# A change to a kernel

A Trainium2 kernel in Tile for eight cores. Each change is traced through the code before it is run; then its result is given, and at the end why.

## The inputs

From the reference program:

~~~python
D_MODEL = 1024
BATCH = 1
SEQ = 512
DEPTH = 2
DEC_BATCH = 1
DEC_SEQ = 512
PAST_LEN = 128
N_META = 16
N_MIXERS = 2
N_GDN_LAYERS = (DEPTH + 1) // 2
N_MLA_LAYERS = DEPTH // 2
NORM_EPS = 1e-6
GDN_HEADS = 8
GDN_DK = 128
GDN_DV = 256
GDN_CONV = 5
GDN_CHUNK = 64
GDN_QK_WIDTH = GDN_HEADS * GDN_DK
GDN_V_WIDTH = GDN_HEADS * GDN_DV
GDN_CONV_CH = 2 * GDN_QK_WIDTH + GDN_V_WIDTH
GDN_IN = GDN_CONV_CH + GDN_V_WIDTH + 4 * GDN_HEADS
MLA_HEADS = 16
MLA_Q_LORA = 512
MLA_KV_LORA = 256
MLA_NOPE = 128
MLA_ROPE = 64
MLA_DQK = MLA_NOPE + MLA_ROPE
MLA_DV = 128
MLA_V_WIDTH = MLA_HEADS * MLA_DV
MLA_IN = MLA_Q_LORA + MLA_KV_LORA + MLA_ROPE + MLA_V_WIDTH
ROPE_THETA = 10000.0
Q_BLOCK = 128
kernel_name = 'hybrid_gdn_mla_bidir_encoder'
_drawn_inputs = setup_float32
def setup_float32(seed: int = 0) -> dict:
    key = jax.random.key(0)
    ks = jax.random.split(key, 20)
    f32 = jnp.float32
    def nrm(k, shape, scale):
        return jax.random.normal(k, shape, f32) * scale
    def gain(k, shape):
        return 1.0 + 0.02 * jax.random.normal(k, shape, f32)
    dt = jnp.exp(jax.random.uniform(ks[6], (N_GDN_LAYERS, 2, GDN_HEADS), f32,
                                    math.log(0.001), math.log(0.1)))
    dt_bias = dt + jnp.log(-jnp.expm1(-dt))
    a_log = jnp.log(jax.random.uniform(ks[5], (N_GDN_LAYERS, 2, GDN_HEADS), f32, 1.0, 16.0))
    return {
        'x_prompt': nrm(ks[0], (BATCH, SEQ, D_MODEL), 1.0),
        'x_sample': nrm(ks[1], (DEC_BATCH, DEC_SEQ, D_MODEL), 1.0),
        'meta_tokens': nrm(ks[2], (N_META, D_MODEL), 1.0),
        'ln_g': gain(ks[3], (DEPTH, D_MODEL)),
        'gdn_w_in': nrm(ks[4], (N_GDN_LAYERS, D_MODEL, GDN_IN), D_MODEL ** -0.5),
        'gdn_conv_w': nrm(ks[7], (N_GDN_LAYERS, GDN_CONV, GDN_CONV_CH), GDN_CONV ** -0.5),
        'gdn_a_log': a_log,
        'gdn_dt_bias': dt_bias,
        'gdn_o_norm_g': gain(ks[8], (N_GDN_LAYERS, GDN_DV)),
        'gdn_w_out': nrm(ks[9], (N_GDN_LAYERS, GDN_V_WIDTH, D_MODEL), GDN_V_WIDTH ** -0.5),
        'mla_w_in': nrm(ks[10], (N_MLA_LAYERS, D_MODEL, MLA_IN), D_MODEL ** -0.5),
        'mla_q_norm_g': gain(ks[11], (N_MLA_LAYERS, MLA_Q_LORA)),
        'mla_kv_norm_g': gain(ks[12], (N_MLA_LAYERS, MLA_KV_LORA)),
        'mla_w_uq': nrm(ks[13], (N_MLA_LAYERS, MLA_Q_LORA, MLA_HEADS * MLA_DQK), MLA_Q_LORA ** -0.5),
        'mla_w_ukv': nrm(ks[14], (N_MLA_LAYERS, MLA_KV_LORA, MLA_HEADS * (MLA_NOPE + MLA_DV)), MLA_KV_LORA ** -0.5),
        'mla_qk_q_g': gain(ks[15], (N_MLA_LAYERS, MLA_DQK)),
        'mla_qk_k_g': gain(ks[16], (N_MLA_LAYERS, MLA_DQK)),
        'mla_w_out': nrm(ks[17], (N_MLA_LAYERS, MLA_V_WIDTH, D_MODEL), MLA_V_WIDTH ** -0.5),
    }
def setup_float32(seed=0):
    import zlib
    import numpy as np
    out = dict(_drawn_inputs(seed))
    spreads = {}
    factors = {'ln_g': 3.461,
     'gdn_o_norm_g': 5.683,
     'mla_q_norm_g': 8.0,
     'mla_kv_norm_g': 8.0,
     'mla_qk_q_g': 8.0,
     'mla_qk_k_g': 8.0}
    for name, (base, spread) in spreads.items():
        noise = np.random.default_rng([zlib.crc32(name.encode()), seed]).standard_normal(out[name].shape)
        drawn = base * np.exp(spread * noise) if base else spread * noise
        out[name] = __import__('jax').numpy.asarray(drawn.astype(out[name].dtype))
    for name, factor in factors.items():
        out[name] = (out[name] * factor).astype(out[name].dtype)
    return out
def setup_inputs():
    return {k: jnp.asarray(v).astype(jnp.bfloat16) for k, v in setup_float32(0).items()}
~~~

## The kernel

This version passes the check below. Parts that the changes do not touch are left out, as marked.

~~~python
import math
import numpy as np
import concourse.bass as bass
from concourse import mybir
from concourse.kernels.custom_comms import mesh
F16 = mybir.dt.float16
BF16 = mybir.dt.bfloat16
F32 = mybir.dt.float32
ACT = mybir.ActivationFunctionType
OP = mybir.AluOpType
AX = mybir.AxisListType
GROUPS = [list(range(8))]
ALL8 = ("core_a", "core_b", "hbm")
EPS = 1e-6
SLOTS = {
    "win": 0,
    "wo": 0,
    "hT0": 12288,
    "hT1": 20480,
    "wuq_b": 28672,
    "cvw": 31744,
    "gg": 31744,
    "dg": 32768,
    "wz": 32768,
    "fr0": 32768,
    "g0": 37888,
    "pre0": 37888,
    "on0": 37888,
    "mt": 39936,
    "so0": 40448,
    "fr1": 40960,
    "junk": 41984,
    "pre1": 42144,
    "xg": 44032,
    "hn0": 46080,
    "qkv0": 46400,
    "mg": 48128,
    "y2": 49152,
    "mn": 50176,
    "vtok0": 50624,
    "h20": 51200,
    "hsend0": 52224,
    "h21": 52224,
    "At0": 53184,
    "hsend1": 53248,
    "fs": 53248,
    "cvc": 54272,
    "st0": 54368,
    "stm": 54400,
    "Af00": 55744,
    "Af01": 58304,
    "Af02": 60864,
    "zs0": 63424,
    "gsc": 63424,
    "wba": 64576,
    "gsel": 65088,
    "gtmp0": 65248,
    "gtmp1": 65344,
    "gtmp2": 65440,
    "wmi": 65536,
    "gtmp3": 65536,
    "qkn0": 65536,
    "gtmp4": 65632,
    "onehot": 65728,
    "alog": 65760,
    "dtb": 65792,
    "na": 65824,
    "wkv_b": 67648,
    "hmT": 69696,
    "Uc0": 71744,
    "ktok0": 73664,
    "kbg00": 74944,
    "kbg01": 76224,
    "kk0": 77504,
    "qkv1": 78848,
    "PT": 78848,
    "lnq": 83072,
    "vrow": 87296,
    "S16_00": 87296,
    "so1": 87296,
    "cr0": 89088,
    "S16_01": 89856,
    "vn00": 92416,
    "kd00": 94976,
    "pmeta": 96256,
    "At1": 96480,
    "cr1": 96480,
    "Af10": 99040,
    "qkn1": 101600,
    "Dc0": 101600,
    "dec00": 102880,
    "xT": 103872,
    "dec01": 103904,
    "eg00": 104928,
    "eg01": 105952,
    "T640": 106976,
    "vtok1": 108096,
    "lnr": 108096,
    "ktok1": 110656,
    "X640": 110656,
    "Dt0": 111680,
    "c16": 112320,
    "Af11": 116512,
    "ze": 116512,
    "Af12": 119072,
    "prob": 120608,
    "zs1": 121632,
    "wuq": 123776,
    "X320": 126848,
    "S16_10": 126848,
    "qn0": 126848,
    "S16_11": 129408,
    "qn1": 129920,
    "vn01": 131968,
    "on1": 131968,
    "sqq": 132992,
    "vn10": 134528,
    "v160": 136064,
    "vn11": 137088,
    "v161": 138624,
    "kbg10": 139648,
    "ec": 140928,
    "rope": 141184,
    "sq": 143296,
    "h11": 143296,
    "rrq": 145408,
    "krz0": 145408,
    "ysend0": 147520,
    "kd01": 149632,
    "ysend1": 149632,
    "krz1": 149632,
    "yr0": 151744,
    "atn00": 153856,
    "yr1": 153856,
    "atn01": 155136,
    "h10": 155968,
    "Tf00": 156416,
    "Tf01": 157696,
    "hg": 158080,
    "qg00": 158976,
    "Uc1": 160192,
    "kn0": 160192,
    "kbg11": 162112,
    "kn1": 162304,
    "kd10": 163392,
    "sqk": 164416,
    "kd11": 164672,
    "kk1": 165952,
    "kg": 166528,
    "atn10": 167232,
    "atn11": 168512,
    "rr": 168640,
    "Tf10": 169792,
    "ckv": 170752,
    "Tf11": 171072,
    "X321": 172352,
    "x": 172864,
    "mo": 174912,
    "wkv": 176960,
    "wT00": 179008,
    "zr0": 179008,
    "wT01": 180288,
    "zr1": 181056,
    "wT10": 181568,
    "wT11": 182848,
    "z20": 183104,
    "Dc1": 184128,
    "z21": 185152,
    "qg01": 185408,
    "qg10": 186464,
    "osend0": 187200,
    "qg11": 187520,
    "dec10": 188576,
    "osend1": 189248,
    "dec11": 189600,
    "Dt1": 190624,
    "orc0": 191296,
    "orc1": 193344,
    "hn10": 195392,
    "eg10": 196448,
    "hn11": 196448,
    "sqh": 197504,
    "rs2": 198560,
    "eg11": 199616,
    "kpe": 199616,
    "T641": 200640,
    "sqp": 200672,
    "X641": 201664,
    "kr": 201728,
    "junk2": 202688,
    "kr2": 202784,
    "beta": 203200,
    "gl": 203296,
    "g16": 203392,
    "decm": 203456,
# ... lines 196 to 206 left out
    "vc": 209984,
    "c32": 210080,
    "rq0": 210144,
    "rq1": 210208,
}
def input_shard_spec():
    return {
        "x_prompt": (None, ALL8, None),
        "x_sample": (None, ALL8, None),
        "gdn_a_log": (None, None, ALL8),
        "gdn_dt_bias": (None, None, ALL8),
        "mla_w_uq": (None, None, ALL8),
        "mla_w_ukv": (None, None, ALL8),
    }
class Lazy:
    def __init__(self, make):
        self.make, self.made = make, {}
    def __getitem__(self, i):
        if i not in self.made:
            self.made[i] = self.make(i)
        return self.made[i]
def _const16():
# ... lines 229 to 240 left out
        ring = (t[:, None] // m == t[None, :] // m) & (t[:, None] // w != t[None, :] // w)
# ... lines 242 to 244 left out
    c["identc"] = np.tile(np.eye(32), (4, 1))
# ... lines 246 to 266 left out
def _rope_tables():
    pos = np.concatenate([16 + np.arange(512).reshape(8, 64), np.arange(16).reshape(8, 2)], 1).reshape(-1).astype(np.float32)
    inv = (10000.0 ** (-np.arange(0, 64, 2, dtype=np.float32) / 64)).astype(np.float32)
    ang = pos[None, :] * inv[:, None]
    cos = np.tile(np.cos(ang), (4, 1))
    sin = np.tile(np.sin(ang), (4, 1))
    return np.concatenate([cos, sin], 1).astype(np.float16)
def _const32():
    c = np.zeros((128, 16), np.float32)
    c[:, 0] = EPS
    c[:, 1] = math.log(128.0 ** -0.5)
    c[:, 2] = math.log(192.0 ** -0.5)
    c[:, 3] = 1.0
    c[:, 4:12] = 1.0
    c[:16, 12] = 1.0
    return c
def kernel(tc, ins, outs):
    from contextlib import ExitStack
    with ExitStack() as st:
        _build(tc, ins, outs, st)
def _build(tc, ins, outs, st):
    nc = tc.nc
    V, S, P, T = nc.vector, nc.scalar, nc.gpsimd, nc.tensor
# ... lines 290 to 292 left out
    def sb(name, shape, dt=F16, bufs=None, tag=None):
        return pool.tile(shape, dt, name=name, tag=tag or name, bufs=bufs or 1, offset=SLOTS[tag or name])
    def ps1(name, shape, dt=F32, b=0):
        if b == "w":
            return pp.tile(shape, dt, name=name, tag="w", bufs=2, offset=12288)
        return pp.tile(shape, dt, name=name, tag=f"g{b}", bufs=4, offset=8192 * b)
    nosync = mybir.DependencyInfo(mybir.DependencyClass.NoSync, mybir.DependencyReason.DATA)
    epoch = {"load": None, "users": []}
    def table(name):
        load = S.preload_act_table_set(name)
        for u in epoch["users"]:
            tc.add_manual_dep(load.ins, u.ins.name, nosync, reason="table order")
        epoch["load"], epoch["users"] = load, []
    marks = {}
    def act(out, in_, f, **kw):
        ins = marks["act"] = S.activation(out=out, in_=in_, func=f, **kw)
        if f in (ACT.Silu, ACT.Exp, ACT.Ln):
            tc.add_manual_dep(ins.ins, epoch["load"].ins.name, nosync, reason="table order")
            epoch["users"].append(ins)
        return ins
    pe = {"last": None, "after": None}
    def behind(ins, prev):
        tc.add_manual_dep(ins.ins, prev.ins.name, nosync, reason="engine order")
        return ins
    def mm(out, l, r, start=True, stop=True):
        pe["last"] = T.matmul(out, l, r, start=start, stop=stop)
        if pe["after"] is not None:
            tc.add_manual_dep(pe["last"].ins, pe["after"].ins.name, nosync, reason="engine order")
        return pe["last"]
    def tt(out, a, b, op=OP.mult, eng=None):
        return (eng or V).tensor_tensor(out, a, b, op)
    def ts(out, a, s, eng=None):
        if eng is P:
            return P.tensor_scalar(out, a, s, 1.0, OP.mult, OP.mult)
        return V.tensor_scalar(out, a, s, None, OP.mult)
    def stt(out, a, s, b, op0=OP.mult, op1=OP.mult):
        return V.scalar_tensor_tensor(out, a, s, b, op0, op1)
    LNEXP, SILU = "natural_log_exp_and_others", "silu_and_others"
# ... lines 331 to 336 left out
    c32d = nc.inline_tensor(_const32(), name="own_c32")
    c32 = sb("c32", [128, 16], F32)
    adma(out=c32[:], in_=c32d[:, :])
    c16n, coff = _const16()
    c16d = nc.inline_tensor(c16n, name="own_c16")
    c16 = sb("c16", [128, c16n.shape[1]], F16)
    dma(out=c16[:, 0:128], in_=c16d[:, 0:128])
    def K(name, r=slice(0, 128), c=None):
        o, w = coff[name]
        if c is None:
            return c16[r, o:o + w]
        return c16[r, o + c.start:o + c.stop]
    mt = sb("mt", [16, 1024], BF16)
    dma(out=mt[:], in_=ins["meta_tokens"][:, :])
    eps = c32[:, 0:1]
    ident = K("ident")
    ident_b = sb("ident_b", [128, 128], BF16)
# ... lines 354 to 374 left out
    def late_loads():
        def dma(**kw):
            return behind(nc.sync.dma_start(**kw), lead)
        nc.sync.dma_start(out=win[:, :, 256:512], in_=wsrc[:, bass.ds(pid * 256 + 2048, 256)].rearrange("(k p) c -> p k c", p=128))
        lead = nc.sync.dma_start(out=win[:, :, 512:768], in_=wsrc[:, bass.ds(pid * 256 + 4096, 256)].rearrange("(k p) c -> p k c", p=128))
# ... lines 380 to 399 left out
    def load_wmi():
        wmi = sb("wmi", [128, 8, 832], BF16)
        for i in range(2):
            dma(out=wmi[:, 4 * i:4 * i + 4, :], in_=wmsrc[:, 4 * i:4 * i + 4, 0:832])
        return wmi
    table("natural_log_exp_and_others")
    junk = sb("junk", [128, 1024], BF16)
    st0 = sb("st0", [128, 4], F32)
    xg = sb("xg", [128, 1024], F16)
    act(junk[:], x[:], ACT.Square, accum_out=st0[:, 0:1])
    tt(xg[:], x[:], g0[:])
    act(st0[:, 1:2], st0[:, 0:1], ACT.Ln, scale=1.0 / 1024, bias=eps)
    act(st0[:, 2:3], st0[:, 1:2], ACT.Exp, scale=-0.5)
    hn0 = sb("hn0", [128, 1024], F16)
    ts(hn0[:], xg[:], st0[:, 2:3])
# ... lines 415 to 428 left out
    tt(mg[:], mt[:], g0[0:16, :])
    act(stm[:, 1:2], stm[:, 0:1], ACT.Ln, scale=1.0 / 1024, bias=eps[0:16])
    act(stm[:, 2:3], stm[:, 1:2], ACT.Exp, scale=-0.5)
    mn = sb("mn", [16, 1024], F16)
    ts(mn[:], mg[:], stm[:, 2:3])
# ... lines 434 to 447 left out
    for i in range(20):
        tap = ts(dg[:, i, :], ident, cvc[:, i // 5, i % 5:i % 5 + 1], eng=P if i % 2 else V)
        if i % 2:
            tc.add_manual_dep(tap.ins, gate.ins.name, nosync, reason="engine order")
# ... lines 452 to 459 left out
    def residual_rows():
        pt = ps1("initc", [128, 8, 128], BF16)
        for k in range(8):
            T.transpose(pt[:, k, :], x[:, 128 * k:128 * k + 128], ident_b[:])
        for b in range(2):
            (S.copy if b else V.tensor_copy)(xT[:, :, b, 0:64], pt[:].rearrange("p k (b t) -> p k b t", b=2)[:, :, b])
        pt = ps1("initd", [128, 8, 2], BF16)
        for k in range(8):
            T.transpose(pt[:, k, :], mo[:, 128 * k:128 * k + 128], ident_b[0:2, 0:2])
        for b in range(2):
            V.tensor_copy(xT[:, :, b, 64:66], pt[:])
    def vectors():
        pt = ps1("inite", [128, 20], BF16)
        T.transpose(pt[:], vrow[:], ident_b[0:20, 0:20])
        V.tensor_copy(vc[:], pt[:])
        for k in range(4):
            wq3 = wuq_b[:, k, :].rearrange("p (h c) -> p h c", h=2)
            ts(wuq[:, k, 0:256].rearrange("p (h c) -> p h c", h=2), wq3[:, :, 0:128], vc[:, 8 + k:9 + k], eng=P)
            ts(wuq[:, k, 256:384].rearrange("p (h c) -> p h c", h=2), wq3[:, :, 128:192], vc[:, 8 + k:9 + k], eng=P)
        for k in range(2):
            ts(wkv[:, k, :], wkv_b[:, k, :], vc[:, 12 + k:13 + k], eng=P)
        ts(rotq[:], K("rot"), vc[:, 17:18], eng=P)
        ts(rotk[:], K("rot"), vc[:, 19:20], eng=P)
# ... lines 483 to 485 left out
    def proj_meta(b, lo, hi):
        pm = ps1("pjma", [128, 6, 16])
        for m in range(lo, hi):
            for k in range(8):
                mm(pm[:, m, :], win[:, k, 128 * m:128 * m + 128], hmT[:, k, 0:16], k == 0, k == 7)
        V.tensor_copy(pmeta[:, lo:hi, :], pm[:, lo:hi, :])
    def proj_qkv(b, ms=(0, 1, 2, 3)):
        if ms[0] == 0:
            P.memset(pre[b][:, :, 0:2], 0.0)
            P.memset(pre[b][:, :, 530:532], 0.0)
        V.tensor_copy(pre[b][:, ms[0]:ms[-1] + 1, 2:18], pmeta[:, ms[0]:ms[-1] + 1, :])
        project(b, ms)
    def proj_z(b):
        table(SILU)
        act(zs[b][:, :, 512:528], pmeta[:, 4:6, :], ACT.Silu)
        project(b, (4, 5))
    def project(b, ms):
        for m in ms:
# ... lines 504 to 512 left out
            else:
                act(zs[b][:, m - 4, 0:512], pm[:], ACT.Silu)
    def zscale(b):
        for m in range(2):
            ts(zs[b][:, m, :], zs[b][:, m, :], vc[:, 14 + m:15 + m])
# ... lines 518 to 525 left out
    def gates():
        for u in (4, 5, 6, 7):
            gate_rows(u)
        finish_gates()
    gps = []
    def gate_rows(u):
        if not gps:
            gps.append(ps1("gata", [128, 9, 32], b=1))
        pb = gps[0]
        for u in (u,):
            for k in range(8):
                if u < 8:
                    for i in range(2):
                        mm(pb[64 * i:64 * i + 64, u, :], hTv[u // 4][:, 2 * (u % 4) + i, k, :], wba[:, k, :],
                           k == 0, k == 7)
                else:
                    mm(pb[:, u, :], hmT[:, k, :], wba[:, k, :], k == 0, k == 7)
    def finish_gates():
# ... lines 544 to 546 left out
        V.tensor_reduce(gsel[:].rearrange("p u a -> p (u a)"), gsc[:].rearrange("p u (a h) -> p (u a) h", h=8),
                        AX.X, OP.add)
        act(gt_[0][:], gsel[:, :, 0:2], ACT.Exp, scale=-1.0)
        V.tensor_scalar(gt_[1][:], gt_[0][:], 1.0, None, OP.add)
        V.reciprocal(beta[:], gt_[1][:])
        tt(gt_[2][:], gsel[:, :, 2:4], dtb[:].unsqueeze(1).to_broadcast([128, 9, 2]), OP.add)
        act(gt_[0][:], gt_[2][:], ACT.Abs)
        act(gt_[1][:], gt_[0][:], ACT.Exp, scale=-1.0)
        act(gt_[3][:], gt_[1][:], ACT.Ln, bias=c32[:, 3:4])
        stt(gt_[4][:], gt_[2][:], 0.0, gt_[3][:], OP.max, OP.add)
        act(na[:], alog[:], ACT.Exp)
        V.tensor_scalar(na[:], na[:], -1.0, None, OP.mult)
        tt(gt_[0][:], gt_[4][:], na[:].unsqueeze(1).to_broadcast([128, 9, 2]))
        tt(gl[:], gt_[0][:].rearrange("p u d -> p d u"), c32[:, 4:13].unsqueeze(1).to_broadcast([128, 2, 9]))
        V.tensor_copy(g16[:], gl[:])
        pc = ps1("gatb", [128, 2, 3, 9], b=1)
        for d, mats in enumerate((("le", "gt", "ones"), ("ge", "lt", "ones"))):
            for i, nm in enumerate(mats):
                mm(pc[:, d, i, :], K(nm), g16[:, d, :])
        act(ec[:], pc[:], ACT.Exp)
    decm = sb("decm", [16, 2, 16], F16)
    egm = sb("egm", [128, 2, 16], F16)
    DM = (("gt", "le", "negf"), ("lt", "ge", "negb"))
    def gsplit(d, u, rows):
        g = sb("gg", [128, 128], F16, bufs=4, tag="gg")
        ts(g[0:rows, 0:rows], K(DM[d][0], slice(0, rows), slice(0, rows)), gl[0:rows, d, u:u + 1], eng=V if u % 2 else P)
        return g
    def meta_decay():
        pd = ps1("mdca", [128, 64], b=1)
        s16 = slice(0, 16)
        for d in range(2):
            g = gsplit(d, 8, 16)
            mm(pd[0:16, 16 * d:16 * d + 16], K("ident", s16, s16), K(DM[d][2], s16, s16), True, False)
            mm(pd[0:16, 16 * d:16 * d + 16], g[0:16, 0:16], K(DM[d][1], s16, s16), False, True)
        act(decm[:], pd[0:16, 0:32].rearrange("p (d j) -> p d j", d=2), ACT.Exp)
        pe = ps1("mdcb", [128, 2, 16], b=1)
        for d in range(2):
            mm(pe[:, d, :], g16[:, d, 8:9].to_broadcast([128, 128]), K(DM[d][1])[:, 0:16])
        act(egm[:], pe[:], ACT.Exp)
    qkv = Lazy(lambda b: sb(f"qkv{b}", [128, 4, 528]))
    qkn = Lazy(lambda b: sb(f"qkn{b}", [128, 2, 528]))
# ... lines 588 to 599 left out
    def conv(b):
        pcm = ps1("convm", [128, 4, 16], b=b)
        for m in range(4):
            pc = ps1("conva", [128, 512], b=b)
            for j in range(5):
                mm(pc[:], dg[:, 5 * m + j, :], pre[b][:, m, 16 + j:528 + j], j == 0, j == 4)
                mm(pcm[:, m, :], dg[:, 5 * m + j, :], pre[b][:, m, j:16 + j], j == 0, j == 4)
            act(qkv[b][:, m, 0:512], pc[:], ACT.Silu)
        act(qkv[b][:, :, 512:528], pcm[:], ACT.Silu)
    def unit_of(b, c):
        return 4 * b + c if c < 4 else 8
    egs = Lazy(lambda b: Lazy(lambda d: sb(f"eg{b}{d}", [128, 512])))
    def decays(b):
        for d in range(2):
            pd = ps1("preph", [128, 4, 128], b=1)
            for c in range(4):
                g = gsplit(d, unit_of(b, c), 128)
                mm(pd[:, c, :], ident, K(DM[d][2]), True, False)
                mm(pd[:, c, :], g[:], K(DM[d][1]), False, True)
            act(dec[b][d][:], pd[:], ACT.Exp)
            pe = ps1("prepi", [128, 4, 128], b=1)
            for c in range(4):
                mm(pe[:, c, :], g16[:, d, unit_of(b, c):unit_of(b, c) + 1].to_broadcast([128, 128]), K(DM[d][1]))
            eg = egs[b][d]
            act(eg[:], pe[:].rearrange("p c j -> p (c j)"), ACT.Exp)
    def masks(b):
        lo, _ = coff["lvl"]
# ... lines 627 to 638 left out
    def unit_norm(b, i, g):
# ... lines 640 to 646 left out
        rr = sb("rrq", [128, 528], F16, bufs=2, tag="rrq")
        act(ln[:, 0:512], pr[:], ACT.Ln, bias=eps)
        act(ln[:, 512:528], prm[:], ACT.Ln, bias=eps)
        if i == 0:
            act(rr[:], ln[:], ACT.Exp, scale=-0.5, bias=c32[:, 1:2])
        else:
            act(rr[:], ln[:], ACT.Exp, scale=-0.5)
        tt(qkn[b][:, i, :], qkv[b][:, i, :], rr[:])
    def prep_keys(b):
# ... lines 656 to 658 left out
        for c in range(4):
            cs = slice(128 * c, 128 * c + 128)
            mm(pkk[:, c, :], kn[:, cs], kn[:, cs])
        pmm = ps1("prepg", [128, 16], b=b)
# ... lines 663 to 671 left out
    def prep_rest(b):
# ... lines 673 to 697 left out
        for c in range(4):
            cs = slice(128 * c, 128 * c + 128)
            mm(pkq[:, c, :], kn[:, cs], qn[:, cs])
        pmm = ps1("preph", [128, 16], b=g)
# ... lines 702 to 708 left out
    Q = [slice(32 * q, 32 * q + 32) for q in range(4)]
    def inverse(b, filler=lambda: None, merge=lambda: None):
        A = [Af[b][n][:].rearrange("p d c j -> p (d c) j") for n in range(3)]
        idc = K("identc")
        def comp_u():
            return sb("Uc", [128, 10, 32], F16, bufs=3, tag=f"Uc{b}")
        def comp_d():
            return sb("Dc", [128, 10, 32], F16, bufs=2, tag=f"Dc{b}")
        def blocks(out, in_):
            for q in range(4):
                (S.copy if q % 2 else V.tensor_copy)(out[Q[q], :, Q[q]], in_[Q[q], :, :])
        def turned(full):
            px = ps1("inva", [128, 10, 32], b=b)
            for u in range(10):
                mm(px[:, u, :], full(u), idc)
            return px
        def evac(out, in_):
            S.copy(out[:, 0:5, :], in_[:, 0:5, :])
            V.tensor_copy(out[:, 5:10, :], in_[:, 5:10, :])
        def stage(Au, Dc, Dt):
# ... lines 729 to 734 left out
            U = Dt
            for _ in range(3):
# ... lines 737 to 741 left out
                U = comp_u()
# ... lines 743 to 745 left out
        Dc = comp_d()
        tt(Dc[:], px[:], idc.unsqueeze(1).to_broadcast([128, 10, 32]), OP.add)
        Dt = sb(f"Dt{b}", [128, 10, 32])
        px = ps1("invd", [128, 10, 32], b=b)
# ... lines 750 to 753 left out
        U = stage(A[1], Dc, Dt)
# ... lines 755 to 762 left out
        for d in range(2):
            F = Tf[b][d]
# ... lines 765 to 776 left out
        X = sb("X32", [128, 4, 32], F16, bufs=2, tag=f"X32{b}")
        S.mul(X[:], px[:], -1.0)
        merge()
        py = ps1("inversef", [128, 4, 32], b=b)
# ... lines 781 to 795 left out
        for d, prs in enumerate((((0, 1), (2, 3)), ((1, 0), (3, 2)))):
            F = Tf[b][d]
            for j, i in prs:
                V.tensor_copy(F[Q[j], 0:4, Q[i]], pyt[Q[j], :, :])
        lo64, hi64 = slice(0, 64), slice(64, 128)
        merge()
        px = ps1("inverseh", [128, 4, 64], b=b)
# ... lines 803 to 805 left out
        X = sb("X64", [128, 4, 64], F16, bufs=2, tag=f"X64{b}")
# ... lines 807 to 814 left out
    def solve_tail(b):
        pe["after"] = None
        for d in range(2):
            pw = ps1("inversej", [128, 4, 128], b=b)
            for c in range(4):
                mm(pw[:, c, :], kbg[b][d][:, c, :], Tf[b][d][:, c, :])
            S.mul(wT[b][d][:, 0:4, :], pw[:], -1.0)
            if d == 1:
                pw = ps1("inversek", [128, 16], b=b)
                mm(pw[:], kbg[b][d][0:16, 4, :], Tf[b][d][0:16, 4, 0:16])
                S.mul(wT[b][d][:, 4, 0:16], pw[:], -1.0)
    S16 = Lazy(lambda b: Lazy(lambda d: sb(f"S16_{b}{d}", [128, 5, 256])))
    vn = Lazy(lambda b: Lazy(lambda d: sb(f"vn{b}{d}", [128, 5, 256])))
    ORD = ((4, 0, 1, 2, 3), (3, 2, 1, 0, 4))
    def chain(b, filler=lambda n: None):
        fills = iter((2, 2, 1, 0, 2, 2, 2, 1))
        for s in range(5):
            for d in range(2):
# ... lines 833 to 835 left out
                if s:
                    filler(next(fills))
                pv = ps1("chaina", [128, 256], b=b)
                mm(pv[0:r, :], Tf[b][d][0:r, c, 0:r], vtok[b][0:r, c, :], True, s == 0)
                if s:
                    mm(pv[0:r, :], wT[b][d][:, c, 0:r], S16[b][d][:, s, :], False, True)
                if d == 0:
                    act(vn[b][d][0:r, c, :], pv[0:r, :], ACT.Identity, scale=beta[0:r, u, d:d + 1])
                else:
                    ts(vn[b][d][0:r, c, :], pv[0:r, :], beta[0:r, u, d:d + 1])
                if s < 4:
                    pu = ps1("chainb", [128, 256], b=b)
                    mm(pu[:], kd[b][d][0:r, c, :], vn[b][d][0:r, c, :])
                    if s == 0:
                        V.tensor_copy(S16[b][d][:, 1, :], pu[:])
                    else:
                        stt(S16[b][d][:, s + 1, :], S16[b][d][:, s, :], ec[:, d, 2, u:u + 1], pu[:], OP.mult, OP.add)
    ysend = Lazy(lambda b: sb(f"ysend{b}", [128, 8, 132]))
    yr = Lazy(lambda b: sb(f"yr{b}", [128, 8, 132]))
    def gout(b):
        junk2 = sb("junk2", [128, 256], BF16, bufs=1, tag="junk2")
        on = sb("on", [128, 5, 256], F16, bufs=1, tag=f"on{b}")
        so = sb("so", [128, 3, 5], F32, bufs=1, tag=f"so{b}")
        V.memset(so[:, 0, :], 1.0)
        pos = {}
        for c in (1, 2, 0, 3, 4):
            r = 128 if c < 4 else 16
            cs = slice(128 * c, 128 * c + r)
            g = c // 2
            if g not in pos:
                pos[g] = ps1("gouta", [128, 2, 256], b=b)
            po = pos[g][:, c % 2, :]
            ops = []
            for d in range(2):
                ops.append((atn[b][d][0:r, c, 0:r], vn[b][d][0:r, c, :]))
                s = ORD[d].index(c)
                if s:
                    ops.append((qg[b][d][:, cs], S16[b][d][:, s, :]))
            for i, (l, rr) in enumerate(ops):
                mm(po[0:r, :], l, rr, i == 0, i == len(ops) - 1)
            act(junk2[0:r, :], po[0:r, :], ACT.Square, accum_out=so[0:r, 0, c:c + 1])
            yield
        act(so[:, 1, :], so[:, 0, :], ACT.Ln, scale=1.0 / 256, bias=eps)
        act(so[:, 2, :], so[:, 1, :], ACT.Exp, scale=-0.5)
        for c in range(5):
            r = 128 if c < 4 else 16
            po = pos[c // 2][0:r, c % 2, :]
            if c % 2:
                act(on[0:r, c, :], po, ACT.Identity, scale=so[0:r, 2, c:c + 1])
            else:
                ts(on[0:r, c, :], po, so[0:r, 2, c:c + 1])
        pt = ps1("goutb", [128, 2, 512], F16, b=b)
        for c in range(4):
            for h in range(2):
                T.transpose(pt[:, h, 128 * c:128 * c + 128], on[:, c, 128 * h:128 * h + 128], ident)
        ptm = ps1("goutc", [128, 2, 16], F16, b=b)
        for h in range(2):
            T.transpose(ptm[:, h, :], on[0:16, 4, 128 * h:128 * h + 128], ident[0:16, 0:16])
        ysv = ysend[b][:].rearrange("p s (h t) -> p h s t", h=2)
        for h in range(2):
            tt(ysv[:, h, :, 0:64], pt[:, h, :].rearrange("p (s t) -> p s t", s=8),
               zs[b][:, h, 0:512].rearrange("p (s t) -> p s t", s=8))
            tt(ysv[:, h, :, 64:66], ptm[:, h, :].rearrange("p (s t) -> p s t", s=8),
               zs[b][:, h, 512:528].rearrange("p (s t) -> p s t", s=8))
        mesh.tile_mesh_alltoall_device(tc, yr[b][:], ysend[b][:], replica_groups=GROUPS, stream=b)
    h1 = Lazy(lambda b: sb(f"h1{b}", [128, 8, 66], F32))
    hn1 = Lazy(lambda b: sb(f"hn1{b}", [128, 8, 66]))
    csend = Lazy(lambda b: sb(f"csend{b}", [128, 7, 66]))
    cr = Lazy(lambda b: sb(f"cr{b}", [128, 8, 462]))
    zr = Lazy(lambda b: sb(f"zr{b}", [128, 16, 64]))
    z2 = Lazy(lambda b: sb(f"z2{b}", [128, 16, 64]))
    def own_out(b, wo1):
        for hf in range(2):
            po = ps1("owna", [128, 4, 66], b="w" if b else 0)
            for m in range(4):
                mc = 128 * (4 * hf + m)
                for kk in range(16):
                    mm(po[:, m, :], wo1[:, kk, mc:mc + 128], yr[b][:, kk // 2, 66 * (kk % 2):66 * (kk % 2) + 66],
                       kk == 0, kk == 15)
                if m == 3:
                    tt(h1[b][:, 4 * hf:4 * hf + 4, :], po[:], xT[:, 4 * hf:4 * hf + 4, b, :], OP.add)
                yield
    def own_rest(b, wmi):
        sq = sb("sqh", [128, 8, 66], BF16, bufs=1, tag="sqh")
        act(sq[:], h1[b][:], ACT.Square)
        pr = ps1("ownb", [128, 66], b="w" if b else 0)
        for k in range(8):
            mm(pr[:], K("ones"), sq[:, k, :], k == 0, k == 7)
        yield
        r = sb("rs1", [128, 2, 66], F32, bufs=1, tag="rs1")
        act(r[:, 0, :], pr[:], ACT.Ln, scale=1.0 / 1024, bias=eps)
        act(r[:, 1, :], r[:, 0, :], ACT.Exp, scale=-0.5)
        hg = sb("hg", [128, 8, 66], F32, bufs=1, tag="hg")
        tt(hg[:], h1[b][:], vc[:, 0:8].unsqueeze(2).to_broadcast([128, 8, 66]))
        marks["hn1", b] = tt(hn1[b][:], hg[:], r[:, 1, :].unsqueeze(1).to_broadcast([128, 8, 66]))
        pc = ps1("ownc", [128, 7, 66], b="w" if b else 0)
        for m in range(6):
            for k in range(8):
                mm(pc[:, m, :], wmi[:, k, 128 * m:128 * m + 128], hn1[b][:, k, :], k == 0, k == 7)
            yield
        for i in range(2):
            for k in range(8):
                mm(pc[64 * i:64 * i + 64, 6, :], wmi[:, k, 768:832], hn1[b][:, k, :], k == 0, k == 7)
        marks["ownc", b] = pe["last"]
        yield
        sc = sb("sqc", [128, 6, 66], BF16, bufs=1, tag="sqc")
        act(sc[:], pc[:, 0:6, :], ACT.Square)
        pr = ps1("ownd", [128, 2, 66], b="w" if b else 0)
        for k in range(4):
            mm(pr[:, 0, :], K("ones"), sc[:, k, :], k == 0, k == 3)
        for k in range(2):
            mm(pr[:, 1, :], K("ones"), sc[:, 4 + k, :], k == 0, k == 1)
        yield
        r2 = sb("rs2", [128, 2, 2, 66], F32, bufs=1, tag="rs2")
        act(r2[:, 0, 0, :], pr[:, 0, :], ACT.Ln, scale=1.0 / 512, bias=eps)
        act(r2[:, 0, 1, :], pr[:, 1, :], ACT.Ln, scale=1.0 / 256, bias=eps)
        act(r2[:, 1], r2[:, 0], ACT.Exp, scale=-0.5)
        tt(csend[b][:, 0:4, :], pc[:, 0:4, :], r2[:, 1, 0, :].unsqueeze(1).to_broadcast([128, 4, 66]))
        tt(csend[b][:, 4:6, :], pc[:, 4:6, :], r2[:, 1, 1, :].unsqueeze(1).to_broadcast([128, 2, 66]))
        V.tensor_copy(csend[b][:, 6, :], pc[:, 6, :])
        mesh.tile_mesh_allgather_device(
            tc, cr[b][:], csend[b][:].rearrange("p k t -> p (k t)"), "R p f -> S p R f", replica_groups=GROUPS, stream=b)
    def zgate(b, wz):
        for g in range(2):
            pz = ps1("zgatea", [128, 8, 64], b="w" if b or g else 0)
            for m in range(8):
                if m == 4:
                    yield
                mc = 128 * (8 * g + m)
                for k in range(8):
                    mm(pz[:, m, :], wz[:, k, mc:mc + 128], hn1[b][:, k, 0:64], k == 0, k == 7)
            gs = slice(8 * g, 8 * g + 8)
            V.tensor_scalar(zr[b][:, gs, :], pz[:], -60.0, None, OP.max)
            yield
    def zfinish(b):
        for g in range(2):
            gs = slice(8 * g, 8 * g + 8)
            ze = sb("ze", [128, 8, 64], F32, bufs=2, tag="ze")
            prev = marks["act"]
            behind(act(ze[:], zr[b][:, gs, :], ACT.Exp, scale=-1.0), prev)
            act(ze[:], ze[:], ACT.Ln, bias=c32[:, 3:4])
            act(z2[b][:, gs, :], ze[:], ACT.Exp, scale=-1.0)
            tt(z2[b][:, gs, :], z2[b][:, gs, :], zr[b][:, gs, :])
    def load_wo1():
        wo1 = sb("wo1", [128, 16, 1024], BF16, tag="wo")
        src = ins["gdn_w_out"][0].rearrange("(k p) c -> p k c", p=128)
        for i in range(4):
            dma(out=wo1[:, 4 * i:4 * i + 4, :], in_=src[:, 4 * i:4 * i + 4, :])
        return wo1
    def load_wz():
        wz = sb("wz", [128, 8, 2048], BF16)
        for i in range(4):
            dma(out=wz[:, 2 * i:2 * i + 2, :], in_=wmsrc[:, 2 * i:2 * i + 2, 832:2880])
        return wz
    def load_wo2():
        wo2 = sb("wo2", [128, 16, 1024], BF16, tag="wo")
        V.tensor_copy(wo2[0:1, 0:16:4, 0:1], cr[1][0:1, 0:4, 0:1])
        src = ins["mla_w_out"][0].rearrange("(k p) c -> p k c", p=128)
        for i in range(4):
            dma(out=wo2[:, 4 * i:4 * i + 4, :], in_=src[:, 4 * i:4 * i + 4, :])
        return wo2
    krz = Lazy(lambda b: Lazy(lambda h: sb(f"krz{h}", [128, 528], bufs=2, tag=f"krz{h}")))
    osend = Lazy(lambda b: sb(f"osend{b}", [128, 2, 8, 64]))
    orc = Lazy(lambda b: sb(f"orc{b}", [128, 2, 8, 64]))
    kn = Lazy(lambda b: sb(f"kn{b}", [128, 2, 528]))
    v16 = Lazy(lambda b: sb(f"v16{b}", [128, 5, 256]))
    qn = Lazy(lambda b: sb(f"qn{b}", [128, 3, 512]))
    rq = Lazy(lambda b: sb(f"rq{b}", [128, 2, 4, 2], F32))
    def gathered(b):
        return cr[b][:].rearrange("p r (k t) -> p r k t", k=7)
    def keys(b):
        g = "w" if b else 0
        P.memset(krz[b][0][64:128, :], 0.0)
        P.memset(krz[b][1][0:64, :], 0.0)
        crv = gathered(b)
        halves = [(slice(264 * i, 264 * i + 264), slice(4 * i, 4 * i + 4)) for i in range(2)]
        kpe = sb("kpe", [128, 528], F16, bufs=1, tag="kpe")
        cp = V.tensor_copy(kpe[:].rearrange("p (r t) -> p r t", r=8), crv[:, :, 6, :])
        if b:
            marks["wo2"] = load_wo2()
        sqp = sb("sqp", [128, 528], BF16, bufs=1, tag="sqp")
        tt(sqp[:], kpe[:], kpe[:])
        sqk = sb("sqk", [128, 2, 528], BF16, bufs=1, tag="sqk")
        kg = sb("kg", [128, 2, 528], F16, bufs=1, tag="kg")
        for h in range(2):
            for cs, rs in halves:
                pk = ps1("keysa", [128, 264], b=g)
                for k in range(2):
                    mm(pk[:].rearrange("p (r t) -> p r t", r=4), wkv[:, k, 256 * h:256 * h + 128], crv[:, rs, 4 + k, :],
                       k == 0, k == 1)
                act(sqk[:, h, cs], pk[:], ACT.Square)
                act(kg[:, h, cs], pk[:], ACT.Identity, scale=vc[:, 18:19])
        marks["keysa", b] = pe["last"]
        yield
        kr = sb("kr", [128, 528], F16, bufs=1, tag="kr")
        kr2 = sb("kr2", [128, 528], F16, bufs=1, tag="kr2")
        stt(kr[:], kpe[:], vc[:, 19:20], cos)
        for cs, rs in halves:
            prot = ps1("keysb", [128, 264], b=g)
            mm(prot[:], rotk[:], kpe[:, cs])
            tt(kr2[:, cs], prot[:], sin[:, cs])
        tt(kr[:], kr[:], kr2[:], OP.add)
        yield
        ln = sb("lnr", [128, 2, 528], F32, bufs=1, tag="lnr")
        rr = sb("rr", [128, 2, 528], F16, bufs=1, tag="rr")
        for h in range(2):
            for cs, rs in halves:
                pr = ps1("keysc", [128, 264], b=g)
                mm(pr[:], K("ones"), sqk[:, h, cs], True, False)
                mm(pr[:], K("selk"), sqp[:, cs], False, True)
                act(ln[:, h, cs], pr[:], ACT.Ln, scale=1.0 / 192, bias=eps)
            act(rr[:, h, :], ln[:, h, :], ACT.Exp, scale=-0.5)
            tt(kn[b][:, h, :], kg[:, h, :], rr[:, h, :])
            hs = slice(64 * h, 64 * h + 64)
            tt(krz[b][h][hs, :], kr[hs, :], rr[hs, h, :])
            yield
    def queries(b):
        g = "w" if b else 0
        crv = gathered(b)
        qv = [a[:].rearrange("p (r t) -> p r t", r=8)[:, :, 0:64] for a in (cos, sin)]
        sqq = []
        for m in (0, 2, 1):
            pq = ps1("qrya", [128, 512], b=g)
            for k in range(4):
                mm(pq[:].rearrange("p (r t) -> p r t", r=8), wuq[:, k, 128 * m:128 * m + 128], crv[:, :, k, 0:64],
                   k == 0, k == 3)
            s = sb("sqq", [128, 512], BF16, bufs=3, tag="sqq")
            act(s[:], pq[:], ACT.Square)
            sqq.append((m, s))
            q = qn[b][:, m, :]
            if m < 2:
                act(q, pq[:], ACT.Identity, scale=vc[:, 16:17])
            else:
                qr = sb("qr", [128, 512], F16, bufs=1, tag="qr")
                S.copy(qr[:], pq[:])
                yield
                pr = ps1("qryb", [128, 512], b=g)
                mm(pr[:], rotq[:], qr[:])
                q2 = sb("q2", [128, 512], F16, bufs=1, tag="q2")
                q3, r3 = (a.rearrange("p (r t) -> p r t", r=8) for a in (q, qr[:]))
                stt(q3, r3, vc[:, 17:18], qv[0])
                tt(q2[:].rearrange("p (r t) -> p r t", r=8), pr[:].rearrange("p (r t) -> p r t", r=8), qv[1])
                tt(q, q, q2[:], OP.add)
            yield
        pss = ps1("qryc", [128, 4, 2], b=g)
        for t in range(4):
            for n, (i, s) in enumerate(sqq):
                mm(pss[:, t, :], s[:, 128 * t:128 * t + 128], K("hsel", c=slice(2 * i, 2 * i + 2)), n == 0, n == 2)
        act(rq[b][:, 0], pss[:], ACT.Ln, scale=1.0 / 192, bias=eps)
        act(rq[b][:, 1], rq[b][:, 0], ACT.Exp, scale=-0.5, bias=c32[:, 2:3])
        yield
    def values(b):
        g = "w" if b else 0
        ckv = sb("ckv", [128, 2, 528], F16, bufs=1, tag="ckv")
        for k in range(2):
            cp = V.tensor_copy(ckv[:, k, :].rearrange("p (r t) -> p r t", r=8), gathered(b)[:, :, 4 + k, :])
        wv = wkv[:].rearrange("p k (h c) -> p k h c", h=2)
        for c in range(5):
            r = 128 if c < 4 else 16
            pv = ps1("vala", [128, 2, 128], b=g)
            for k in range(2):
                mm(pv[0:r], ckv[:, k, 128 * c:128 * c + r], wv[:, k, :, 128:256], k == 0, k == 1)
            (S.copy if c % 2 or b == 0 else V.tensor_copy)(v16[b][0:r, c, :], pv[0:r].rearrange("p h c -> p (h c)"))
        yield
    def scores(b, h):
        PT = sb("PT", [128, 5, 512], F16, bufs=2, tag="PT")
        sm = sb("sm", [128, 4, 4], F32, bufs=2, tag="sm")
        for t in range(4):
            yield
            qs = slice(128 * t, 128 * t + 128)
            pS = pp.tile([128, 528], F32, name="scorea", tag="sc", bufs=2, offset=0)
            cuts = (slice(0, 512), slice(512, 528))
            for s in cuts:
                mm(pS[:, s], qn[b][:, h, qs], kn[b][:, h, s], True, False)
            for s in cuts:
                mm(pS[:, s], qn[b][:, 2, qs], krz[b][h][:, s], False, True)
            V.tensor_reduce(sm[:, t, 0:1], pS[:], AX.X, OP.max)
            V.tensor_scalar(sm[:, t, 1:2], sm[:, t, 0:1], rq[b][:, 1, t, h:h + 1], -1.0, OP.mult, OP.mult)
            pr = sb("prob", [128, 528], F16, bufs=3, tag="prob")
            act(pr[:], pS[:], ACT.Exp, scale=rq[b][:, 1, t, h:h + 1], bias=sm[:, t, 1:2], accum_out=sm[:, t, 2:3])
            V.reciprocal(sm[:, t, 3:4], sm[:, t, 2:3])
            ts(pr[:], pr[:], sm[:, t, 3:4])
            pT = pp.tile([128, 5, 128], F16, name="scoreb", tag="pt", bufs=2, offset=8192)
            for c in range(4):
                T.transpose(pT[:, c, :], pr[:, 128 * c:128 * c + 128], ident)
            T.transpose(pT[0:16, 4, :], pr[:, 512:528], ident)
            (S.copy if t % 2 else V.tensor_copy)(PT[:, 0:4, qs], pT[:, 0:4, :])
            S.copy(PT[0:16, 4, qs], pT[0:16, 4, :])
        yield
        po = pp.tile([128, 512], F32, name="scorec", tag="pt", bufs=2, offset=8192)
        for c in range(5):
            r = 128 if c < 4 else 16
            mm(po[:], v16[b][0:r, c, 128 * h:128 * h + 128], PT[0:r, c, :], c == 0, c == 4)
        S.copy(osend[b][:, h], po[:].rearrange("p (s t) -> p s t", s=8))
        mesh.tile_mesh_alltoall_device(tc, orc[b][:, h], osend[b][:, h], replica_groups=GROUPS, stream=(b, h))
    fr = Lazy(lambda b: sb(f"fr{b}", [128, 2, 8, 256], BF16))
    h2 = Lazy(lambda b: sb(f"h2{b}", [128, 8, 64], BF16))
    def final(b, h, wo2):
        y2 = sb("y2", [128, 8, 64], F16, bufs=2, tag="y2")
        tt(y2[:], orc[b][:, h], z2[b][:].rearrange("p (r h) t -> p h r t", h=2)[:, h])
        ov = outs[b][0].rearrange("(r t) c -> t r c", t=64)
        for hf in range(2):
            ms = slice(4 * hf, 4 * hf + 4)
            po = ps1("finala", [128, 4, 64], b="w")
            for m in range(4):
                mc = 128 * (4 * hf + m)
                for r in range(8):
                    mm(po[:, m, :], wo2[:, 2 * r + h, mc:mc + 128], y2[:, r, :], r == 0, r == 7)
            if h == 0:
                tt(h1[b][:, ms, 0:64], po[:], h1[b][:, ms, 0:64], OP.add)
                yield
                continue
            tt(h2[b][:, ms, :], po[:], h1[b][:, ms, 0:64], OP.add)
            pf = ps1("finalb", [128, 256], BF16, b="w")
            for m in range(4):
                T.transpose(pf[64 * (m // 2):64 * (m // 2) + 64, 128 * (m % 2):128 * (m % 2) + 128],
                            h2[b][:, 4 * hf + m, :], ident_b[:])
            fs = sb("fs", [128, 256], BF16, bufs=2, tag="fs")
            V.tensor_copy(fs[:], pf[:])
            mesh.tile_mesh_allgather_device(
                tc, fr[b][:, hf], fs[:], "R p f -> S p R f", replica_groups=GROUPS, stream=(b, hf))
            for j in range(2):
                co = 512 * hf + 256 * j
                (dma if j else adma)(out=ov[:, :, co:co + 256], in_=fr[b][64 * j:64 * j + 64, hf])
            yield
    proj_meta(0, 0, 2)
    for u in (8, 0, 1, 2, 3):
        gate_rows(u)
    proj_qkv(0, (0, 1))
    gates()
    proj_meta(0, 2, 6)
    proj_qkv(0, (2, 3))
    meta_decay()
    decays(0)
    masks(0)
    decays(1)
    proj_z(0)
    conv(0)
    vectors()
    zscale(0)
    table(LNEXP)
    def run(gen):
        for _ in gen:
            pass
    prep_keys(0)
    proj_qkv(1, (0, 1))
    run(inverse(0))
    prep_rest(0)
    masks(1)
    proj_qkv(1, (2, 3))
    proj_z(1)
    conv(1)
    zscale(1)
    table(LNEXP)
    prep_keys(1)
    solve_tail(0)
    residual_rows()
    queue = [None]
    def filler(n=1):
        if n:
            pe["after"] = None
            for _ in range(n):
                next(queue[0], None)
            pe["after"] = pe["last"]
    def merge():
        if queue[1] is None:
            pe["after"] = None
            run(queue[0])
            queue[1] = True
            prep_rest(1)
            queue[0] = own_all(0)
        filler()
    def own_all(b):
        yield from own_out(b, wo1)
        yield from own_rest(b, wmi)
    wmi = load_wmi()
    wo1 = load_wo1()
    inv = inverse(1, filler, merge)
    next(inv)
    chain(0)
    queue = [gout(0), None]
    run(inv)
    pe["after"] = None
    wz = load_wz()
    solve_tail(1)
    chain(1, filler)
    pe["after"] = None
    run(queue[0])
    def then(gen):
        next(gen, None)
        pe["after"] = pe["last"]
    run(gout(1))
    zg = zgate(0, wz)
    next(zg)
    next(zg)
    ks, qs = keys(0), queries(0)
    for gen in (ks, ks, qs):
        next(gen)
    own = own_out(1, wo1)
    for i in range(8):
        pe["after"] = None
        then(own)
        if i in (2, 4):
            next(ks if i == 2 else qs)
    next(qs)
    pe["after"] = None
    rest = own_rest(1, wmi)
    then(rest)
    next(qs)
    pe["after"] = None
    for _ in range(8):
        next(rest)
    pe["after"] = pe["last"]
    next(qs)
    first = scores(0, 0)
    next(first)
    next(first)
    pe["after"] = None
    run(rest)
    pe["after"] = pe["last"]
    next(ks)
    next(first)
    run(values(0))
    next(first)
    next(zg)
    next(zg)
    pe["after"] = None
    ks, qs, vs = keys(1), queries(1), values(1)
    next(ks)
    wo2 = marks["wo2"]
    pe["after"] = marks["keysa", 1]
    next(first)
    next(ks)
    run(first)
    second = scores(0, 1)
    next(second)
    for gens in ((qs,), (ks, qs, qs), (ks, qs), (qs, vs)):
        next(second)
        for gen in gens:
            next(gen)
    run(second)
    pe["after"] = None
    third = scores(1, 0)
    next(third)
    zfinish(0)
    zg = zgate(1, wz)
    for _ in range(4):
        then(third)
        next(zg)
    fin = final(0, 0, wo2)
    then(fin)
    run(fin)
    run(third)
    fourth = scores(1, 1)
    next(fourth)
    next(fourth)
    zfinish(1)
    pe["after"] = None
    run(final(0, 1, wo2))
    then(fourth)
    run(fourth)
    pe["after"] = pe["last"]
    run(final(1, 0, wo2))
    pe["after"] = pe["last"]
    run(final(1, 1, wo2))
~~~

## The check

Each version is built for the chip and then run in the instruction-level simulator with its race detector on. The run must end, and the outputs must be finite and agree with the reference within bounds. A version can fail by a data race, a semaphore race, a deadlock, NaN or inf, wrong values, a read of memory that it has not written, or a refusal by the build. The simulator fills memory that was never written with NaN and refuses most reads of bytes that still belong to an earlier tile. Tile gives a tile its slot at its first write; tiles of one tag take their slots in the order in which the code first writes them, while other ready work may be reordered; a deadlock over slots is found when the kernel is built. The race detector takes semaphore waits and drains, with what follows from them, as order. Queue order serves between TensorE's matmuls and transposes, except in the row-tile case below; on another engine it does not order a compute instruction's write after an earlier compute instruction's read, whatever the distance. It also counts as data races, when nothing orders them, two engines on one PSUM bank and 32-partition quadrant, reads included; two matmuls from different row tiles of one tiling mode into one bank and quadrant; and two Pool instructions in which different Q7 cores both read or both write the same 16 partitions, the cores being counted from each operand's start partition. A wait on an engine's compute instruction covers its earlier compute instructions. Most reads of SBUF or PSUM bytes last written under another tensor's name are refused, padding included.

## Change 1, to the kernel above

~~~diff
--- before.py
+++ after.py
@@ -965,17 +965,19 @@
                 for k in range(8):
                     mm(pz[:, m, :], wz[:, k, mc:mc + 128], hn1[b][:, k, 0:64], k == 0, k == 7)
             gs = slice(8 * g, 8 * g + 8)
-            V.tensor_scalar(zr[b][:, gs, :], pz[:], -60.0, None, OP.max)
+            if b:
+                V.tensor_copy(zr[b][:, gs, :], pz[:])
+            else:
+                V.tensor_scalar(zr[b][:, gs, :], pz[:], -60.0, None, OP.max)
             yield
-    def zfinish(b):
-        for g in range(2):
-            gs = slice(8 * g, 8 * g + 8)
-            ze = sb("ze", [128, 8, 64], F32, bufs=2, tag="ze")
-            prev = marks["act"]
-            behind(act(ze[:], zr[b][:, gs, :], ACT.Exp, scale=-1.0), prev)
-            act(ze[:], ze[:], ACT.Ln, bias=c32[:, 3:4])
-            act(z2[b][:, gs, :], ze[:], ACT.Exp, scale=-1.0)
-            tt(z2[b][:, gs, :], z2[b][:, gs, :], zr[b][:, gs, :])
+    def zfinish(g):
+        gs = slice(8 * g, 8 * g + 8)
+        ze = sb("ze", [128, 8, 64], F32, bufs=2, tag="ze")
+        prev = marks["act"]
+        behind(act(ze[:], zr[0][:, gs, :], ACT.Exp, scale=-1.0), prev)
+        act(ze[:], ze[:], ACT.Ln, bias=c32[:, 3:4])
+        act(z2[0][:, gs, :], ze[:], ACT.Exp, scale=-1.0)
+        tt(z2[0][:, gs, :], z2[0][:, gs, :], zr[0][:, gs, :])
     def load_wo1():
         wo1 = sb("wo1", [128, 16, 1024], BF16, tag="wo")
         src = ins["gdn_w_out"][0].rearrange("(k p) c -> p k c", p=128)
@@ -1242,6 +1244,7 @@
     rest = own_rest(1, wmi)
     then(rest)
     next(qs)
+    zfinish(0)
     pe["after"] = None
     for _ in range(8):
         next(rest)
@@ -1256,7 +1259,6 @@
     next(ks)
     next(first)
     run(values(0))
-    next(first)
     next(zg)
     next(zg)
     pe["after"] = None
@@ -1265,6 +1267,7 @@
     wo2 = marks["wo2"]
     pe["after"] = marks["keysa", 1]
     next(first)
+    zfinish(1)
     next(ks)
     run(first)
     second = scores(0, 1)
@@ -1276,23 +1279,34 @@
     run(second)
     pe["after"] = None
     third = scores(1, 0)
+    fin = final(0, 0, wo2)
     next(third)
-    zfinish(0)
-    zg = zgate(1, wz)
-    for _ in range(4):
-        then(third)
-        next(zg)
-    fin = final(0, 0, wo2)
+    then(third)
+    then(third)
+    then(fin)
+    then(third)
     then(fin)
     run(fin)
     run(third)
     fourth = scores(1, 1)
     next(fourth)
-    next(fourth)
-    zfinish(1)
-    pe["after"] = None
-    run(final(0, 1, wo2))
     then(fourth)
+    fin = final(0, 1, wo2)
+    then(fin)
+    then(fourth)
+    then(fin)
+    run(fin)
+    zg = zgate(1, wz)
+    next(zg)
+    then(zg)
+    then(fourth)
+    next(zg)
+    then(zg)
+    then(fourth)
+    table(SILU)
+    for g in range(2):
+        gs = slice(8 * g, 8 * g + 8)
+        act(z2[1][:, gs, :], zr[1][:, gs, :], ACT.Silu)
     run(fourth)
     pe["after"] = pe["last"]
     run(final(1, 0, wo2))
~~~

### Trace

1. The diff, hunk by hunk.
 - `zgate`: for b=1 the evacuation becomes `V.tensor_copy(zr[b][:, gs, :], pz[:])` without the clamp at -60. It touches a tag "w" PSUM bank and `zr1`.
 - `zfinish(g)`: now one half of batch 0. It touches `ze`, `zr0`, `z20`.
 - `zfinish(0)` moves up, after `then(rest); next(qs)`.
 - One `next(first)` is removed after `run(values(0))`.
 - `zfinish(1)` comes after the `next(first)` that follows `keys(1)`'s first step.
 - The tail: `final(0, 0, wo2)` now starts inside `third`, `final(0, 1, wo2)` inside `fourth`, and `zgate(1, wz)` comes after both. Then `table(SILU)` and two Silu activations write `z21`. It touches tags sc, pt and w, SBUF `wz`, `y2`, `fr0`, `fs`, `h20`, and the `pe["after"]` chain. One `pe["after"] = None` is removed.

2. `zgate` without the clamp. The clamp protected `Exp(-z)` in `zfinish`. Batch 1 now uses `ACT.Silu` directly, so no large exponential is formed. The copy reads fp32 PSUM and writes F16 SBUF on VectorE, which may read PSUM. It closes.

3. Does `zfinish(0)` read a written half? `zg = zgate(0, wz)` gets two `next` calls earlier. Trip one runs m=0..3 and stops at `if m == 4: yield`. Trip two runs m=4..7, writes `zr[0][:, 0:8, :]` and yields. `zfinish(0)` reads 0:8, so it is written. Two more `next(zg)` write 8:16 before `zfinish(1)`, which reads 8:16. Both halves of `z20` are written before `final(0, ...)` reads them. Closed.

4. Slots of the moved `zfinish`. `ze` is 8*64*4 = 2048 bytes, two buffers, 116512 to 120608; it overlaps `Af11` and `Af12`, which belong to batch 1's inverse. `run(inv)` is earlier. `z20` is 183104 to 185152; it overlaps `wT11` (182848 to 184128) and `Dc1`. `wT11` is read in `chain(1, filler)`, earlier than the new place. No later user of those older tiles is printed. Closed.

5. The removed `next(first)`. `scores` yields at t=0, 1, 2, 3 before each body, then once before `po`. The nexts of `first` are now: to yield t0; body 0; body 1 (after `next(ks)`); body 2 (after `pe["after"] = marks["keysa", 1]`). `run(first)` then does body 3, the last yield and `po`. All is drained. `values(0)` still comes before `po`. Closed.

6. Table order at the end. `fourth` is stepped: `next` to yield t0; `then` body 0; `then` body 1 after the first `then(fin)`; `then` body 2 after zgate's first half; `then` body 3 after its second half. So all its Exp activations come before `table(SILU)`, and `table` makes the load follow every recorded user. After it come `run(fourth)`, with `S.copy` only, and `final(1, ...)`, which has no activation. Each Silu depends on the new load. `zr[1]` is full: `next`, `then`, `next`, `then` on `zg` complete both halves. Silu gives z times sigmoid(z), the same function as before. Closed.

7. PSUM tag "w" at offset 12288, two banks of 2 KiB. `final(0, 1)` runs to its end before `zgate(1)` starts, and each `pz` is evacuated by its `tensor_copy`. sc covers banks 0 to 3 and pt banks 4 and 5, so w (banks 6 and 7) is apart from them. Closed.

8. SBUF of the tail: is anything that `final(0, 0)` writes placed over a tile that `zgate(1, wz)` still reads?
 - `wz = sb("wz", [128, 8, 2048], BF16)`: 8*2048*2 = 32768 bytes per partition from `"wz": 32768`, so 32768 to 65536.
 - `"y2": 49152`: 8*64*2 = 1024 bytes, two buffers, 49152 to 51200. Inside `wz`.
 - `"fr0": 32768`: 2*8*256*2 = 8192 bytes, 32768 to 40960. Inside `wz`.
 - `"h20": 51200` to 52224 and `"fs": 53248` to 54272. Inside `wz`.
 Before the change, `for _ in range(4): then(third); next(zg)` traced all of `zgate(1, wz)` ahead of `fin = final(0, 0, wo2)`, so the last read of `wz` came before the first write of `y2`. Now `then(fin)` traces `tt(y2[:], orc[b][:, h], ...)` while 128 matmuls of `zgate(1)` on `wz[:, k, mc:mc + 128]` are yet to come. The suspicion is real: `y2` takes its slot at its first write, and those bytes stay with `wz` until its last reader.

9. Could the scheduler escape by running `zgate(1)`'s matmuls early? `final(0, 0)`'s first body has `mm(po[:, m, :], wo2[...], y2[:, r, :], ...)`, which needs `y2`. `then(fin)` ends with `pe["after"] = pe["last"]`, the last of these matmuls. From then on `mm` adds `tc.add_manual_dep(pe["last"].ins, pe["after"].ins.name, ...)` to every matmul:
 - the next `then(third)` body is behind it, and its last matmul becomes `pe["after"]`;
 - the second `then(fin)`, `run(fin)` and `run(third)` are behind that;
 - `then(fourth)`, the `then(fin)` of `final(0, 1)`, `then(fourth)`, `then(fin)` move the mark on;
 - `zg = zgate(1, wz); next(zg)`: its first matmul is behind the then-current mark.
 No line sets `pe["after"] = None` between the first `then(fin)` and `next(zg)`; the one that stood before `run(final(0, 1, wo2))` is deleted. So every reader of `wz` in `zgate(1)` is behind `final(0, 0)`'s matmuls by recorded edges.

10. The circle: `y2`'s write waits for the release of `wz`; that release waits for `zgate(1)`'s matmuls, including m=7, g=1; those are behind `final(0, 0)`'s matmuls; those read `y2`. No order satisfies it. The second `y2` buffer does not help: both (49152 and 50176) lie in `wz`. The earlier `zfinish` calls do not bear on it. `fr0`, `h20` and `fs` in `final(0, 1)` meet the same obstacle, later.

11. Would the outcome instead be a refused read, `zgate(1)` reading `wz` bytes overwritten by `y2`? That needs `y2` to get its bytes while `wz` is live. Since slots are given at first write, with waits for the earlier holder, and a cycle over slots is found at build, the deadlock is met first. The refused read remains the lesser alternative, should placement by a fixed offset not wait.

12. Weighing. Steps 2 to 7 close. Steps 8 to 10 give a cycle that no schedule avoids: `final(0, 0)`'s `y2` lies on `wz` at 49152, and `zgate(1, wz)` was moved behind it. Forecast: the build finds a deadlock over slots.

Verdict before the run: it deadlocks (chance of passing: 3 in 100).

### Result

The version deadlocked.

~~~text
concourse.bass_interp.DeadlockException: Deadlock detected!
Tile fr0_3283 (needed by I-3285, InstRemoteDMABroadcastHostgenTriggerAnt from custom_comms/mesh.py::135) is waiting for a slot of tag 'fr0' (without tag= or offset=, a tile's tag is its name) of pool 'sb' (bufs=1); live tiles on the bytes of that tag's free slots: wz_1882.
Tile y2_3094 (needed by I-3095, InstTensorTensor from kernel.py::323) is waiting for a slot of tag 'y2' (without tag= or offset=, a tile's tag is its name) of pool 'sb' (bufs=2); live tiles on the bytes of that tag's free slots: wz_1882.
If tiles on the same bytes must be live at the same time, give one of them other bytes, for example with offset= or a larger ring window.
Core 0, ins I-3097, InstMatmult from kernel.py::318 deadlocked waiting for instruction I-3095, InstTensorTensor from kernel.py::323 to complete in instruction I-3097
Core 0, ins I-3098, InstMatmult from kernel.py::318 deadlocked waiting for instruction I-3095, InstTensorTensor from kernel.py::323 to complete in instruction I-3098
Core 0, ins I-3098, InstMatmult from kernel.py::318 deadlocked waiting for instruction I-3097, InstMatmult from kernel.py::318 to start in instruction I-3098
Core 0, ins I-3099, InstMatmult from kernel.py::318 deadlocked waiting for instruction I-3098, InstMatmult from kernel.py::318 to start in instruction I-3099
Core 0, ins I-3102, InstMatmult from kernel.py::318 deadlocked waiting for instruction I
~~~

## Trying a fix

Steps 8 to 10 found this: `y2_3094` (I-3095) waits on `wz_1882`, and I-3097's matmul waits on I-3095; `fr0_3283` waits likewise. The message is cut. `h20` and `fs` share the slip. A repair must take all four off `wz`; `wmi`'s dead bytes keep the new order.

~~~diff
--- before.py
+++ after.py
@@ -23,5 +23,5 @@
     "dg": 32768,
     "wz": 32768,
-    "fr0": 32768,
+    "fr0": 65536,
     "g0": 37888,
     "pre0": 37888,
@@ -36,13 +36,13 @@
     "qkv0": 46400,
     "mg": 48128,
-    "y2": 49152,
+    "y2": 73728,
     "mn": 50176,
     "vtok0": 50624,
-    "h20": 51200,
+    "h20": 75776,
     "hsend0": 52224,
     "h21": 52224,
     "At0": 53184,
     "hsend1": 53248,
-    "fs": 53248,
+    "fs": 76800,
     "cvc": 54272,
     "st0": 54368,
~~~

`wmi` holds 65536 to 78848 and is last read in `own_rest(1, wmi)`, before `final(0, 0)`. The four tiles take 8192 + 2048 + 1024 + 1024 = 12288 bytes, ending at 77824, below `PT`. `fr1` and `h21` stay on `wz`, but are first written after `zgate(1)`. The risk is a second fault hidden so far: an order edge among the moved generators, or the Silu table load. The arithmetic closes, so a pass is likely. Chance of passing: 85 in 100.

The patched version passed the check.

The run confirms that with `y2`, `fr0`, `h20` and `fs` off `wz` the reordered code passes (on no chip). The patch cures the fault and keeps the whole change; the four tiles now wait for `wmi`'s last reader. "A repair must take all four off `wz`" is too strong: tracing `zgate(1, wz)` before `final(0, 0, wo2)` would also break the circle.

## Why change 1 failed

A tile takes its bytes at its first write, once the earlier holder is released; the rule comes from the check and the message. The original has the same offsets, but its loop `then(third)`, `next(zg)` finished `zgate(1, wz)` before `final(0, 0, wo2)`, so no reader of `wz` stood behind a tile placed on its bytes.

On a chip. The build stops while the instructions are being ordered, so no program exists and nothing reaches a chip.

The trace in hindsight. The forecast of a deadlock was right. Step 8 decided it, and steps 9 and 10 closed the cycle through `pe["after"]`. Step 11's doubt, a refused read instead, is settled: the build stopped on the cycle first. Steps 2 to 7 closed the remaining edits; the failing build ended before anything was simulated, but the patched version, which keeps those edits and changes only four offsets, passed with them, though none was tested alone.

To carry over. When work is moved ahead of the last reader of a tile, compare the fixed byte ranges of everything the moved work writes with that tile's range, then check whether anything, be it an engine-order edge, data or a shared slot, puts the reader behind the moved work.
